# A change to a kernel

A Trainium2 kernel in raw Bass for eight cores. Each change is traced through the code before it is run; then its result is given, and at the end why.

## The inputs

From the reference program:

~~~python
D_MODEL = 4096
BATCH = 2
SEQ = 4096
DEPTH = 1
N_BRANCHES = 2
POOL_WIDTH = D_MODEL // 2
CONV_WIDTH = D_MODEL // 2
POOL_WINDOWS = (2, 4, 8, 16)
N_POOL_GROUPS = len(POOL_WINDOWS)
POOL_GROUP_DIM = POOL_WIDTH // N_POOL_GROUPS
CONV_K = 3
NORM_EPS = 1e-6
SPLIT_SIZES = (POOL_WIDTH, POOL_WIDTH, CONV_WIDTH, CONV_WIDTH, CONV_WIDTH, CONV_WIDTH,
               N_BRANCHES * D_MODEL)
PROJ_WIDTH = sum(SPLIT_SIZES)
SPLIT_POINTS = tuple(int(v) for v in np.cumsum(SPLIT_SIZES)[:-1])
def setup_inputs(seed: int = 0) -> dict:
    key = jax.random.key(seed)
    ks = jax.random.split(key, 11)
    d = D_MODEL
    x = jax.random.normal(ks[0], (BATCH, SEQ, d), jnp.float32)
    norm_w = 1.0 + 0.02 * jax.random.normal(ks[1], (DEPTH, d), jnp.float32)
    w_in = jax.random.normal(ks[2], (DEPTH, d, PROJ_WIDTH), jnp.float32) * d ** -0.5
    pool_w = jax.random.normal(ks[3], (DEPTH, N_POOL_GROUPS, POOL_GROUP_DIM, POOL_GROUP_DIM), jnp.float32) * POOL_GROUP_DIM ** -0.5
    pool_scale = 1.0 + 0.1 * jax.random.normal(ks[4], (DEPTH, POOL_WIDTH), jnp.float32)
    conv_w = jax.random.normal(ks[5], (DEPTH, CONV_K, CONV_WIDTH), jnp.float32) * CONV_K ** -0.5
    conv_b = 0.02 * jax.random.normal(ks[6], (DEPTH, CONV_WIDTH), jnp.float32)
    gate_b = 0.02 * jax.random.normal(ks[7], (DEPTH, N_BRANCHES, d), jnp.float32)
    w_branch = jax.random.normal(ks[8], (DEPTH, N_BRANCHES, POOL_WIDTH, d), jnp.float32) * POOL_WIDTH ** -0.5
    w_out = jax.random.normal(ks[9], (DEPTH, d, d), jnp.float32) * d ** -0.5
    final_norm_w = 1.0 + 0.02 * jax.random.normal(ks[10], (d,), jnp.float32)
    return {"x": x, "norm_w": norm_w, "w_in": w_in, "pool_w": pool_w,
            "pool_scale": pool_scale, "conv_w": conv_w, "conv_b": conv_b,
            "gate_b": gate_b, "w_branch": w_branch, "w_out": w_out,
            "final_norm_w": final_norm_w}
~~~

## The kernel

This version passes the check below. Parts that the changes do not touch are left out, as marked.

~~~python
import contextlib
import numpy as np
import concourse.bass as bass
import concourse.mybir as mybir
from concourse.bass_utils import run_bass_kernel_spmd
F32 = mybir.dt.float32
BF16 = mybir.dt.bfloat16
AF = mybir.ActivationFunctionType
ALU = mybir.AluOpType
NCORES = 8
D = 4096
TH = 512
T = 2 * TH
HALO = 16
TU = HALO + T
EPS = 1e-6
WINDOWS = (2, 4, 8, 16)
PC_NORMW = 0
PC_PSCALE = 32
PC_CW0 = 48
PC_CW1 = 64
PC_CW2 = 80
PC_CB = 96
PC_GB0 = 112
PC_GB1 = 144
PC_FNW = 176
NPRM = 208
M3, M1, M5, M7, M4, M6, M2 = range(7)
NT = 7
FIRST = 2
GROUPS = []
# ... lines 32 to 34 left out
        GROUPS += [("uc", _p), ("cc", _p), ("bc", _p), ("zc", _p)]
GROUPS += [("gt", _n) for _n in range(FIRST + 4, 29)] + [("gl", _n) for _n in (29, 30, 31)] + [("gh", _n) for _n in (29, 30, 31)]
NA = len(GROUPS)
GATES = [(_n % 2, _n // 2) for _n in range(32)]
BRANCHES = ([(0, 0), (0, 1), (1, 0), (1, 1)] + [(_n % 2, _n // 2) for _n in range(4, 28)]
            + [(0, 14), (0, 15), (1, 14), (1, 15)])
GROUPS += [("br", _n) for _n in range(32)]
NB = len(GROUPS)
GROUPS += [("wl", _n) for _n in range(3)] + [("wh", _n) for _n in range(3)] + [("wo", _n) for _n in range(3, 16)]
NG = len(GROUPS)
HALF_KINDS = ("gl", "gh", "br", "wl", "wh")
PLACE, TURN, BEFORE = [], [], []
# ... lines 47 to 57 left out
HALO_KINDS = ("up", "uc", "cc")
HALOS_BEFORE = [0]
for _k, _i in GROUPS:
    HALOS_BEFORE.append(HALOS_BEFORE[-1] + (_k in HALO_KINDS))
LEVELS_BEFORE = [0]
for _n in range(8):
    LEVELS_BEFORE.append(LEVELS_BEFORE[-1] + 2 * (_n // 2 + 1))
WIN_PAIRS = [g for g in GROUPS[:NA] if g[0] not in ("gl", "gh")] + [("gt", _n) for _n in (29, 30, 31)]
WIN_INDEX = {g: n for n, g in enumerate(WIN_PAIRS)}
WSLOT = 2048
RAW = {"22": 0, "21": 1, "12": 2, "11": 3}
RAW_ORDER = ("22", "21", "12", "11")
def has_halo(g):
    return GROUPS[g][0] in HALO_KINDS
def build_program():
    nc = bass.Bass("TRN2", target_bir_lowering=False)
    x_d = nc.dram_tensor("x", [16, 128, 4 * TH], F32, kind="ExternalInput").ap()
    xh_d = nc.dram_tensor("xh", [128, 32 * HALO], F32, kind="ExternalInput").ap()
    prm_d = nc.dram_tensor("prm", [128, NPRM], F32, kind="ExternalInput").ap()
    pos_d = nc.dram_tensor("pos", [128, 16], F32, kind="ExternalInput").ap()
    win_d = nc.dram_tensor("win", [len(WIN_PAIRS), 4, 128, 2048], F32, kind="ExternalInput").ap()
    pw_d = nc.dram_tensor("pw", [4, 128, 2048], F32, kind="ExternalInput").ap()
    wf_d = nc.dram_tensor("wf", [8, 128, 2048], F32, kind="ExternalInput").ap()
    wbr_d = nc.dram_tensor("wbr", [32, 4, 128, 1024], F32, kind="ExternalInput").ap()
    wo_d = nc.dram_tensor("wo", [16, 4, 128, 2048], F32, kind="ExternalInput").ap()
    out_d = nc.dram_tensor("outT", [16, 128, 4 * TH], F32, kind="ExternalOutput").ap()
    ys_d = nc.dram_tensor("ys_hold", [NT, 128, 16 * TH], BF16).ap()
    gate_d = nc.dram_tensor("gate_hold", [32, 128, 4 * TH], F32).ap()
    mg_d = nc.dram_tensor("mg_hold", [NT, 128, 16 * TH], BF16).ap()
    xn_d = nc.dram_tensor("xn_hold", [16, 128, 4 * TH], F32).ap()
    es = contextlib.ExitStack()
    with es:
        def sbuf(name, cols, dt):
            return es.enter_context(nc.sbuf_tensor(name, [128, cols], dt))
        AREA = 16 * NT * TH // 2
        WCOLS = 2 * TU
        BIG = sbuf("BIG", AREA + 2 * WCOLS, F32)
        WR = sbuf("WR", 11 * WSLOT, BF16)
        SV = sbuf("SV", 7 * TH, F32)
        PL = sbuf("PL", 8 * TH, BF16)
        STG = sbuf("STG", NT * TH, BF16)
        PW = sbuf("PW", 2048, BF16)
# ... lines 100 to 105 left out
        ps = [es.enter_context(nc.psum_tensor(f"ps{i}", [128, 512], F32)) for i in range(8)]
        def semaphore(name):
            return es.enter_context(nc.semaphore(name))
        def semaphores(names):
            return [semaphore(n) for n in names.split()]
        pe_prod, pe_h21, pe_h12, pe_halo, pe_mix, pe_hsum, pe_sums, pe_first, pe_fsum = semaphores(
            "pe_prod pe_h21 pe_h12 pe_halo pe_mix pe_hsum pe_sums pe_first pe_fsum")
        s3_copied, s1_copied, s4_copied, ha_copied, hb_copied = semaphores(
            "s3_copied s1_copied s4_copied ha_copied hb_copied")
        zp_silu, zc_silu, y_scaled, gate_sig, x_squared, xh_squared, hrs_root, rs_root, h_copied, first_sig = semaphores(
            "zp_silu zc_silu y_scaled gate_sig x_squared xh_squared hrs_root rs_root h_copied first_sig")
        xn_squared, frs_root = semaphores("xn_squared frs_root")
        t3_made, t1_made, t7_made, t4_made, t6_made = semaphores("t3_made t1_made t7_made t4_made t6_made")
        c12_made, d2_made, c11_made, c21_made, d1_made, c22_made = semaphores(
            "c12_made d2_made c11_made c21_made d1_made c22_made")
        ones_set, inv_min, inv_set, acc_made, hacc_made, mean_made, rs_made = semaphores(
            "ones_set inv_min inv_set acc_made hacc_made mean_made rs_made")
        hmean_made, hrs_made, h_raw, h_sums, hh_made = semaphores("hmean_made hrs_made h_raw h_sums hh_made")
        lvl_made, pl_made, t16_made, pl_fixed, pool_y, pool_tiles = semaphores(
            "lvl_made pl_made t16_made pl_fixed pool_y pool_tiles")
        cv_made, y_tap1, y_tap0, y_gated, conv_y, conv_tiles = semaphores(
            "cv_made y_tap1 y_tap0 y_gated conv_y conv_tiles")
        gh_made, xl_made, g_mul, m_raw, m_tiles = semaphores("gh_made xl_made g_mul m_raw m_tiles")
        xn_made, facc_made, fmean_made, frs_made, fin_made = semaphores("xn_made facc_made fmean_made frs_made fin_made")
        w_in = [semaphore(f"w{i}") for i in range(16)]
        pw_in, prm_in, pos_in, xh_in = semaphores("pw_in prm_in pos_in xh_in")
        x_in = [semaphore(f"x{i}") for i in range(16)]
        ys_out, mg_out, first_out = semaphores("ys_out mg_out first_out")
        gate_out = [semaphore(f"go{i}") for i in range(3)]
        gate_in = [semaphore(f"gi{i}") for i in range(4)]
        lo_in = [semaphore(f"lo{i}") for i in range(NT)]
        hi_in = [semaphore(f"hi{i}") for i in range(NT)]
        xr_in = [semaphore(f"xr{i}") for i in range(3)]
        xn_out = [semaphore(f"xo{i}") for i in range(3)]
        out_done = semaphore("out_done")
        block = es.enter_context(nc.Block())
        BIGb = BIG[:, :].bitcast(BF16)
        TILES = BIGb[:, 0:16 * NT * TH].rearrange("q (p t c) -> q p t c", p=16, t=NT)
        WA = BIG[:, AREA:AREA + WCOLS]
        WB = BIG[:, AREA + WCOLS:AREA + 2 * WCOLS]
        PLf = PL[:, :].bitcast(F32)
# ... lines 147 to 152 left out
        D2 = SV[:, 6 * TH:7 * TH]
        def tile(p, t):
            return BIGb[:, (p * NT + t) * TH:(p * NT + t + 1) * TH]
        def stg(t):
            return STG[:, t * TH:(t + 1) * TH]
        def raw(g, which, cols):
            at = (4 * (PLACE[g] // 2) + RAW[which]) * WSLOT + PLACE[g] % 2 * 1024
            return WR[:, at:at + cols]
        def shared(i, cols):
            return WR[:, (8 + i) * WSLOT:(8 + i) * WSLOT + cols]
        def wcols(g):
            return 1024 if GROUPS[g][0] in HALF_KINDS else 2048
        def weights(g, m):
            n = wcols(g)
            return {M3: shared(0, n), M1: shared(1, n), M4: shared(2, n), M5: raw(g, "22", n), M7: raw(g, "21", n),
                    M6: raw(g, "12", n), M2: raw(g, "11", n)}[m]
        def bank(g, name):
            return ps[4 * (g % 2) + "ABCD".index(name)]
        def halo_bank(g):
            return bank(g + 1, "B")
        def pcol(c):
            return prm[:, c:c + 1]
        def chunk(area, ch):
            return area[:, ch * T:(ch + 1) * T]
        def quadrant(area, th, ch):
            return area[:, ch * T + th * TH:ch * T + (th + 1) * TH]
        def padded(area, ch):
            return area[:, ch * TU:(ch + 1) * TU]
        def gate_area(n):
            return PLf if n < FIRST + 4 or n == 31 else WA if n % 2 == 0 else WB
        def gate_store(n):
            return (0, n - FIRST) if n < FIRST + 4 else (0, 4) if n == 31 else (1 + n % 2, (n - FIRST - 4) // 2)
        SHARED3 = WR[:, 8 * WSLOT:11 * WSLOT].rearrange("q (i c) -> q i c", i=3)[:, :, 1024:2048].bitcast(F32)
        PIECES = [WR[:, (8 + i) * WSLOT + 1024:(9 + i) * WSLOT].bitcast(F32) for i in range(3)] + [PWf[:, 512:1024]]
        GATE_BUF = [None, WB, WA, PLf]
        def gate_quadrant(n, th, ch):
            if n % 4 == 0:
                return PIECES[2 * ch + th]
            return quadrant(GATE_BUF[n % 4], th, ch)
        def gate_loaded(n):
            return (32 if n % 4 == 0 else 16) * (n // 4 + 1)
        XR = [WA, WB, PLf]
        def dest(g, th, ch):
            kind, n = GROUPS[g]
            if kind in ("up", "uc"):
                return padded(WA, ch)[:, HALO + th * TH:HALO + (th + 1) * TH]
            if kind in ("zp", "cc"):
                return quadrant(WB, th, ch)
            if kind in ("bc", "zc"):
                return quadrant(WA, th, ch)
            if kind in ("gt", "gl"):
                return quadrant(gate_area(n), th, ch)
            return {(0, 0): D2, (0, 1): S3[g % 2], (1, 0): S4[g % 2], (1, 1): S1[g % 2]}[th, ch]
        def pool_chunk(n, ch):
            return 4 * (n // 2) + n % 2 + 2 * ch
        def tensor_program(t):
            def bank_free(g, name):
                if g < 2:
                    t.wait_ge(first_sig, FIRST_OUT.index(4 * g + "ABCD".index(name)) + 1)
                    return
                t.wait_ge({"A": c22_made, "B": d2_made, "C": c11_made, "D": c21_made}[name], g - 1)
                kind, n = GROUPS[g - 2]
                if kind == "zp":
                    t.wait_ge(pool_y, 4 * (n + 1))
            def activations(g, m):
                kind, n = GROUPS[g]
                if g == 0:
                    t.wait_ge(h_sums, 16 * 5)
                    t.wait_ge(h_copied, 16 * 2)
                elif kind == "br":
                    t.wait_ge((lo_in if BRANCHES[n][0] == 0 else hi_in)[m], 16)
                elif kind == "wl":
                    t.wait_ge(lo_in[m], 32)
                elif kind == "wh":
                    t.wait_ge(hi_in[m], 32)
            def operand(g, m, k):
                kind, n = GROUPS[g]
                upper = kind in ("gh", "wh") or kind == "br" and BRANCHES[n][0] == 1
                return tile(8 * upper + k, m)
            def product(g, m, name, fresh, halo=None):
                K = wcols(g) // 128
                w = weights(g, m)
                activations(g, m)
                ins = None
                for k in range(K):
                    if GROUPS[g][0] == "wh" and k == K - 1 and m == M3:
                        t.wait_ge(m_tiles, 16)
                    if halo is not None:
                        which, ch, first, made = halo
# ... lines 242 to 247 left out
                    ins = t.matmul(bank(g, name)[:, 0:TH], w[:, k * 128:(k + 1) * 128], operand(g, m, k),
                                   start=fresh and k == 0, stop=k == K - 1, skip_group_check=not fresh)
                ins.then_inc(pe_prod, 1)
            def loaded(g, which):
                t.wait_ge(w_in[4 * PLACE[g] + RAW[which]], 16 * TURN[g])
# ... lines 253 to 330 left out
        SQ = [PLf[:, 0:T], PLf[:, T:2 * T]]
        XP = [BIG[:, p * 4 * TH:(p + 1) * 4 * TH] for p in range(16)]
        ACC = SV[:, 0:T]
        RSA = SV[:, 2 * TH:4 * TH]
        RSB = SV[:, 4 * TH:6 * TH]
        HX = STGf[:, 2 * TH:3 * TH]
        HSQ = STGf[:, 0:TH]
        HRS = D2[:, 0:64]
        HRAW = [PL[:, 0:4 * TH], PL[:, 4 * TH:8 * TH]]
        FIRST_OUT = [0, 5, 2, 1, 3, 4, 6, 7]
        FIRST_SEM = [0, 1, 2, 3, 8, 9, 10, 11]
        FACC = [STGf[:, 0:TH], STGf[:, TH:2 * TH]]
        FSQ = STGf[:, 2 * TH:3 * TH]
        FRS = STGf[:, 0:T]
        FROOT = SV[:, 0:T]
        def scalar_program(a):
# ... lines 347 to 364 left out
            for p in range(16):
                a.wait_ge(h_raw, 2 * (p + 1))
                a.activation(out=tile(p, M3), in_=HRAW[p % 2][:, 0:TH], func=AF.Copy).then_inc(h_copied, 1)
                a.activation(out=tile(p, M4), in_=HRAW[p % 2][:, 3 * TH:4 * TH], func=AF.Copy).then_inc(h_copied, 1)
            a.wait_ge(h_copied, 16 * 2)
            a.wait_ge(h_sums, 16 * 5)
            a.wait_ge(pe_first, 16)
            for b in FIRST_OUT:
                n, ch, th = b // 4, b // 2 % 2, b % 2
                br, m = GATES[n]
                a.activation(out=quadrant((PLf, WB)[n], th, ch), in_=ps[b][:, 0:TH], func=AF.Sigmoid,
                             bias=pcol((PC_GB0, PC_GB1)[br] + m + 16 * ch)).then_inc(first_sig, 1)
            def copies_free(g):
                if g < 2:
# ... lines 379 to 382 left out
                if kind == "gh":
                    a.wait_ge(gh_made, 4 * (n - 28))
                elif kind == "br":
                    a.wait_ge(g_mul, 4 * (n + 1))
                elif kind == "wl":
                    a.wait_ge(xl_made, 4 * (n + 1))
                elif kind in ("wh", "wo"):
                    a.wait_ge(xn_made, 4 * (n + 1))
                else:
                    a.wait_ge(c22_made, g - 1)
            def functions(g):
                kind, n = GROUPS[g]
                if kind == "zp":
                    a.wait_ge(c22_made, g + 1)
                    for ch in range(2):
                        a.activation(out=chunk(WB, ch), in_=chunk(WB, ch), func=AF.Silu).then_inc(zp_silu, 1)
                elif kind == "cc":
                    a.wait_ge(cv_made, 6 * (n + 1))
# ... lines 401 to 404 left out
                elif kind == "zc":
                    a.wait_ge(c22_made, g + 1)
                    for ch in range(2):
                        a.activation(out=chunk(WA, ch), in_=chunk(WA, ch), func=AF.Silu).then_inc(zc_silu, 1)
                elif kind in ("gt", "gh"):
                    br, m = GATES[n]
                    if kind == "gt":
                        a.wait_ge(c22_made, g + 1)
                    else:
                        a.wait_ge(gh_made, 4 * (n - 28))
                    for ch in range(2):
                        area = chunk(gate_area(n), ch)
                        a.activation(out=area, in_=area, func=AF.Sigmoid,
                                     bias=pcol((PC_GB0, PC_GB1)[br] + m + 16 * ch)).then_inc(gate_sig, 1)
                elif kind in ("wh", "wo"):
                    for i in range(4):
# ... lines 421 to 430 left out
            for g in range(NG):
# ... lines 432 to 440 left out
                if has_halo(g):
# ... lines 442 to 452 left out
                    for ch, copied in ((0, ha_copied), (1, hb_copied)):
                        to = hc[:, ch * HALO:(ch + 1) * HALO] if kind == "cc" else padded(WA, ch)[:, 0:HALO]
                        a.activation(out=to, in_=halo_bank(g)[:, ch * HALO:(ch + 1) * HALO],
                                     func=AF.Copy).then_inc(copied, 1)
                a.wait_ge(pe_prod, NT * g + M4 + 1)
                a.activation(out=S4[i], in_=bank(g, "D")[:, 0:TH], func=AF.Copy).then_inc(s4_copied, 1)
            functions(NG - 1)
            a.wait_ge(fmean_made, 2)
            a.activation(out=FROOT, in_=FRS, func=AF.Sqrt).then_inc(frs_root, 1)
        def vector_program(v):
            def add(out, in0, in1):
                return v.tensor_tensor(out=out, in0=in0, in1=in1, op=ALU.add)
            def sub(out, in0, in1):
                return v.tensor_tensor(out=out, in0=in0, in1=in1, op=ALU.subtract)
            def mul(out, in0, in1):
                return v.tensor_tensor(out=out, in0=in0, in1=in1, op=ALU.mult)
            def loaded(g, which):
                v.wait_ge(w_in[4 * PLACE[g] + RAW[which]], 16 * TURN[g])
            def sums_first(g):
                n = wcols(g)
                if GROUPS[g] == ("wo", 3):
                    v.wait_ge(m_raw, 64)
                loaded(g, "22")
                loaded(g, "12")
                if g:
                    v.wait_ge(pe_prod, NT * (g - 1) + M3 + 1)
                sub(shared(0, n), raw(g, "12", n), raw(g, "22", n)).then_inc(t3_made, 1)
                loaded(g, "11")
                if g:
                    v.wait_ge(pe_prod, NT * (g - 1) + M1 + 1)
                add(shared(1, n), raw(g, "11", n), raw(g, "22", n)).then_inc(t1_made, 1)
            def sum_t4(g):
                n = wcols(g)
                loaded(g, "21")
                if g:
                    v.wait_ge(pe_prod, NT * (g - 1) + M4 + 1)
                sub(shared(2, n), raw(g, "21", n), raw(g, "11", n)).then_inc(t4_made, 1)
            def sum_t7(g):
                n = wcols(g)
                if has_halo(g):
                    v.wait_ge(pe_h21, HALOS_BEFORE[g] + 1)
                add(raw(g, "21", n), raw(g, "21", n), raw(g, "22", n)).then_inc(t7_made, 1)
            def sum_t6(g):
                n = wcols(g)
                if has_halo(g):
                    v.wait_ge(pe_h12, HALOS_BEFORE[g] + 1)
                add(raw(g, "12", n), raw(g, "11", n), raw(g, "12", n)).then_inc(t6_made, 1)
            def area_free(g):
                kind, n = GROUPS[g]
                if kind == "up" and n == 0:
                    v.wait_ge(h_raw, 32)
                elif kind == "up" and n % 2 or kind == "zp" and n % 2 == 0 or kind == "uc" and n % 2 == 0:
                    v.wait_ge(pl_fixed, 2 * (n if kind == "up" else n + 2))
                elif kind == "up" or kind in ("uc", "cc") and n % 2:
                    v.wait_ge(conv_y, 4 * n)
                elif kind == "zp":
                    v.wait_ge(pool_y, 4 * n)
                elif kind == "cc":
                    v.wait_ge(pool_y, 4 * (n + 2))
                elif kind == "bc":
                    v.wait_ge(y_tap0, 2 * (n + 1))
                elif kind == "zc":
                    v.wait_ge(y_gated, 2 * (n + 1))
                elif kind in ("gt", "gl"):
                    buf, before = gate_store(n)
                    if before:
                        v.wait_ge(gate_out[buf], 16 * before)
                    elif n >= FIRST + 4:
                        v.wait_ge(conv_y, 32)
                elif kind == "gh" and n > 29:
                    v.wait_ge(gh_made, 4 * (n - 29))
                elif kind == "br" and n == 0:
                    v.wait_ge(gh_made, 12)
                elif kind == "br":
                    v.wait_ge(g_mul, 4 * n)
                elif kind == "wl" and n == 0:
                    v.wait_ge(g_mul, 4 * 32)
                elif kind == "wl":
                    v.wait_ge(xl_made, 4 * n)
                elif kind == "wh" and n == 0:
                    v.wait_ge(xl_made, 12)
                elif kind in ("wh", "wo"):
                    v.wait_ge(xn_made, 4 * n)
            def c12(g):
                area_free(g)
                v.wait_ge(s3_copied, g + 1)
                v.wait_ge(pe_prod, NT * g + M5 + 1)
                add(dest(g, 0, 1), bank(g, "B")[:, 0:TH], S3[g % 2]).then_inc(c12_made, 1)
            def c11(g):
                v.wait_ge(s4_copied, g + 1)
                v.tensor_tensor(out=D2, in0=S4[g % 2], in1=bank(g, "B")[:, 0:TH], op=ALU.subtract).then_inc(d2_made, 1)
                v.wait_ge(pe_prod, NT * g + M7 + 1)
                v.wait_ge(d2_made, g + 1)
                add(dest(g, 0, 0), bank(g, "C")[:, 0:TH], D2).then_inc(c11_made, 1)
            def c21_c22(g):
                v.wait_ge(pe_prod, NT * g + M2 + 1)
                v.wait_ge(s1_copied, g + 1)
                v.tensor_tensor(out=S1[g % 2], in0=S1[g % 2], in1=bank(g, "D")[:, 0:TH],
                                op=ALU.subtract).then_inc(d1_made, 1)
                add(dest(g, 1, 0), bank(g, "D")[:, 0:TH], S4[g % 2]).then_inc(c21_made, 1)
                v.wait_ge(d1_made, g + 1)
                add(dest(g, 1, 1), bank(g, "A")[:, 0:TH], S1[g % 2]).then_inc(c22_made, 1)
            def tiles_of(dst, made):
                add(dst(M1), dst(M3), dst(M4))
                add(dst(M5), dst(M3), dst(M7))
                add(dst(M2), dst(M6), dst(M4))
                sub(dst(M7), dst(M7), dst(M4))
                sub(dst(M6), dst(M6), dst(M3)).then_inc(made, 1)
            RAW_TILE = {(0, 0): M3, (0, 1): M7, (1, 0): M6, (1, 1): M4}
            def up_pool(g, n):
                G = n // 2
# ... lines 564 to 573 left out
                for ch in range(2):
                    if n or ch:
                        v.wait_ge(pl_fixed, 2 * n + ch)
                    U = padded(WA, ch)
# ... lines 578 to 595 left out
            def stg_free(n):
                if n:
                    v.wait_ge(ys_out, 16 * n)
            def zp_y(n):
                stg_free(4 * (n // 2) + n % 2)
                v.wait_ge(zp_silu, 2 * (n + 1))
                for i in range(4):
                    ch, th = i // 2, i % 2
                    v.wait_ge(pe_mix, 4 * n + i + 1)
                    v.scalar_tensor_tensor(out=stg(RAW_TILE[th, ch]), in0=bank(GROUPS.index(("zp", n)), "BCDA"[i])[:, 0:TH],
                                           scalar=pcol(PC_PSCALE + pool_chunk(n, ch)), in1=quadrant(WB, th, ch),
                                           op0=ALU.mult, op1=ALU.mult).then_inc(pool_y, 1)
            def zp_tiles(n):
                v.wait_ge(pool_y, 4 * (n + 1))
                tiles_of(stg, pool_tiles)
            def cc_v(g, n):
                v.wait_ge(c22_made, g + 1)
                for ch in range(2):
                    for th in range(2):
                        V = padded(WA, ch)[:, HALO + th * TH:HALO + (th + 1) * TH]
                        mul(V, V, quadrant(WB, th, ch)).then_inc(cv_made, 1)
                    v.wait_ge((ha_copied, hb_copied)[ch], HALOS_BEFORE[g] + 1)
                    Vh = padded(WA, ch)[:, 0:HALO]
                    mul(Vh, Vh, hc[:, ch * HALO:(ch + 1) * HALO]).then_inc(cv_made, 1)
            def cc_taps(n):
                for tap, col, made in ((1, PC_CW1, y_tap1), (2, PC_CW0, y_tap0)):
                    for ch in range(2):
                        c = n + 8 * ch
                        if tap == 1:
                            v.wait_ge(y_scaled, 2 * n + ch + 1)
                            v.wait_ge(cv_made, 6 * (n + 1))
                        else:
                            v.wait_ge(y_tap1, 2 * n + ch + 1)
                        v.scalar_tensor_tensor(out=chunk(WB, ch), in0=padded(WA, ch)[:, HALO - tap:TU - tap],
                                               scalar=pcol(col + c), in1=chunk(WB, ch), op0=ALU.mult,
                                               op1=ALU.add).then_inc(made, 1)
            def bc_gate(g, n):
                v.wait_ge(c22_made, g + 1)
                v.wait_ge(y_tap0, 2 * (n + 1))
                for ch in range(2):
                    mul(chunk(WB, ch), chunk(WB, ch), chunk(WA, ch)).then_inc(y_gated, 1)
            def zc_y(n):
                stg_free(4 * (n // 2) + 2 + n % 2)
                v.wait_ge(y_gated, 2 * (n + 1))
                for ch in range(2):
                    v.wait_ge(zc_silu, 2 * n + ch + 1)
                    for th in range(2):
                        mul(stg(RAW_TILE[th, ch]), quadrant(WB, th, ch), quadrant(WA, th, ch)).then_inc(conv_y, 1)
            def zc_tiles(n):
                v.wait_ge(conv_y, 4 * (n + 1))
                tiles_of(stg, conv_tiles)
            def gate_add(g, n):
                v.wait_ge(c22_made, g + 1)
                for th in range(2):
                    for ch in range(2):
                        q = quadrant(gate_area(n), th, ch)
                        add(q, q, dest(g, th, ch)).then_inc(gh_made, 1)
            def br_gate(g, n):
                br, m = BRANCHES[n]
                v.wait_ge(gate_in[n % 4], gate_loaded(n))
                v.wait_ge(c22_made, g + 1)
                for th in range(2):
                    for ch in range(2):
                        q = gate_quadrant(n, th, ch)
                        mul(q, q, dest(g, th, ch)).then_inc(g_mul, 1)
                if br == 0:
                    return
                n0 = BRANCHES.index((0, m))
                dst = stg
                if m == 15:
                    v.wait_ge(pe_prod, NT * NB)
                    def dst(t):
                        return tile(15, t)
                if m == 0:
                    v.wait_ge(ys_out, 16 * 16)
                elif m < 15:
                    v.wait_ge(mg_out, 16 * m)
                v.wait_ge(g_mul, 4 * (n + 1))
                for th in range(2):
                    for ch in range(2):
                        add(dst(RAW_TILE[th, ch]), gate_quadrant(n0, th, ch), gate_quadrant(n, th, ch)).then_inc(m_raw, 1)
                v.wait_ge(m_raw, 4 * (m + 1))
                tiles_of(dst, m_tiles)
            def wo_add(g, n):
                v.wait_ge(xr_in[n % 3], 16 * (n // 3 + 1))
                v.wait_ge(c22_made, g + 1)
                for ch in range(2):
                    for th in range(2):
                        q = quadrant(XR[n % 3], th, ch)
                        add(q, q, dest(g, th, ch)).then_inc(xl_made if GROUPS[g][0] == "wl" else xn_made, 1)
            def wo_squares(n):
                for i in range(4):
                    ch, th = i // 2, i % 2
                    k = 4 * n + i
                    v.wait_ge(xn_squared, k + 1)
                    if k < 2:
                        v.sem_inc(facc_made, 1)
                        continue
                    v.wait_ge(facc_made, k)
                    add(FACC[th], FACC[th], FSQ).then_inc(facc_made, 1)
            def first_use(g):
                kind, n = GROUPS[g]
# ... lines 698 to 709 left out
                    br_gate(g, n)
                elif kind == "gh":
                    gate_add(g, n)
                elif kind in ("wl", "wh", "wo"):
                    wo_add(g, n)
            def second_use(g):
                kind, n = GROUPS[g]
                if kind == "zp":
                    zp_tiles(n)
                elif kind == "zc":
                    zc_tiles(n)
                elif kind in ("wh", "wo"):
                    wo_squares(n)
# ... lines 723 to 731 left out
            for i in range(5):
                half = 256 >> i
                v.wait_ge(hacc_made, i + 1)
                add(HSQ[:, 0:half], HSQ[:, 0:half], HSQ[:, half:2 * half]).then_inc(hacc_made, 1)
            v.wait_ge(pe_hsum, 1)
            v.tensor_scalar(out=HRS[:, 0:16], in0=ps[2][:, 0:HALO], scalar1=1.0 / D, scalar2=EPS, op0=ALU.mult,
                            op1=ALU.add).then_inc(hmean_made, 1)
            v.wait_ge(hrs_root, 1)
            v.reciprocal(out=HRS[:, 32:48], in_=HRS[:, 16:32]).then_inc(hrs_made, 1)
# ... lines 741 to 761 left out
            for p in range(16):
                H = HRAW[p % 2]
# ... lines 764 to 821 left out
        FINAL_ORDER = [13, 14, 15] + list(range(13))
        def final_area(n):
            if n >= 13:
                return XR[n % 3]
            if n < 2:
                return WR[:, 4 * n * 1024:4 * (n + 1) * 1024].bitcast(F32)
            return BIG[:, (n - 2) * 4 * TH:(n - 1) * 4 * TH]
        def sync_program(s):
# ... lines 830 to 832 left out
            for p in range(16):
                s.dma_start(out=XP[p], in_=x_d[p]).then_inc(x_in[p], 16)
            s.wait_ge(first_sig, 8)
            for n in range(FIRST):
                br, m = GATES[n]
                s.dma_start(out=gate_d[2 * m + br], in_=(PLf, WB)[n][:, 0:4 * TH]).then_inc(first_out, 16)
            def gate_away(n):
                br, m = GATES[n]
                s.wait_ge(gate_sig, 2 * (n + 1 - FIRST))
                s.dma_start(out=gate_d[2 * m + br], in_=gate_area(n)[:, 0:4 * TH]).then_inc(
                    gate_out[gate_store(n)[0]], 16)
            STG3 = STG[:, :].rearrange("q (t c) -> q t c", t=NT)
            for kind, n in GROUPS[:NA]:
                if kind == "zp" or kind == "zc":
                    c = n if kind == "zp" else 8 + n
                    s.wait_ge(pool_tiles if kind == "zp" else conv_tiles, n + 1)
                    s.dma_start(out=ys_d[:, :, c * TH:(c + 1) * TH].rearrange("t q c -> q t c"),
                                in_=STG3).then_inc(ys_out, 16)
                elif kind == "gt":
                    gate_away(n)
            def residual(n):
                s.dma_start(out=XR[n % 3][:, 0:4 * TH], in_=x_d[n]).then_inc(xr_in[n % 3], 16)
            def gates_back(n):
                br, m = BRANCHES[n]
                if n % 4:
                    s.dma_start(out=GATE_BUF[n % 4][:, 0:4 * TH], in_=gate_d[2 * m + br]).then_inc(gate_in[n % 4], 16)
                    return
                g4 = gate_d[2 * m + br].rearrange("q (i c) -> q i c", i=4)
                s.dma_start(out=SHARED3, in_=g4[:, 0:3]).then_inc(gate_in[0], 16)
                s.dma_start(out=PIECES[3], in_=g4[:, 3]).then_inc(gate_in[0], 16)
            def at_group(kind, n):
                return NT * GROUPS.index((kind, n))
            s.wait_ge(pe_mix, 32)
            s.wait_ge(pe_prod, at_group("gl", 29))
            s.wait_ge(gate_out[0], 16 * 4)
            gates_back(0)
            s.wait_ge(ys_out, 16 * 16)
            for m in range(NT):
                s.wait_ge(pe_prod, at_group("gl", 31) + m + 1)
                s.dma_start(out=TILES[:, 0:8, m], in_=ys_d[m][:, 0:8 * TH].rearrange("q (p c) -> q p c", p=8)).then_inc(
                    lo_in[m], 16)
            gate_away(29)
            s.wait_ge(gate_out[2], 16 * 12)
            gates_back(1)
            gate_away(30)
            s.wait_ge(gate_out[1], 16 * 13)
            gates_back(2)
            for m in range(NT):
                s.wait_ge(pe_prod, at_group("gh", 31) + m + 1)
                s.dma_start(out=TILES[:, 8:16, m],
                            in_=ys_d[m][:, 8 * TH:16 * TH].rearrange("q (p c) -> q p c", p=8)).then_inc(hi_in[m], 16)
            gate_away(31)
            s.wait_ge(gate_out[0], 16 * 5)
            gates_back(3)
            def merged_out(m):
                s.wait_ge(m_tiles, m + 1)
                s.dma_start(out=mg_d[:, :, m * TH:(m + 1) * TH].rearrange("t q c -> q t c"), in_=STG3).then_inc(mg_out, 16)
            for m in range(14):
                merged_out(m)
                for n in range(4, 32):
                    if BRANCHES[n - 4][1] == m:
                        gates_back(n)
            s.wait_ge(mg_out, 16 * 14)
            for m in range(NT):
                s.wait_ge(pe_prod, NT * (NA + 29) + m + 1)
                s.dma_start(out=TILES[:, 0:8, m], in_=mg_d[m][:, 0:8 * TH].rearrange("q (p c) -> q p c", p=8)).then_inc(
                    lo_in[m], 16)
            merged_out(14)
            residual(0)
            s.wait_ge(mg_out, 16 * 15)
            for m in range(NT):
                s.wait_ge(pe_prod, NT * (NB - 1) + m + 1)
                s.dma_start(out=TILES[:, 8:15, m],
                            in_=mg_d[m][:, 8 * TH:15 * TH].rearrange("q (p c) -> q p c", p=7)).then_inc(hi_in[m], 16)
            s.wait_ge(m_tiles, 16)
            residual(1)
            residual(2)
            for n in range(13):
                s.wait_ge(xn_made, 4 * (n + 1))
                s.wait_ge(xn_squared, 4 * (n + 1))
                s.dma_start(out=xn_d[n], in_=XR[n % 3][:, 0:4 * TH]).then_inc(xn_out[n % 3], 16)
                s.wait_ge(xn_out[n % 3], 16 * (n // 3 + 1))
                residual(n + 3)
            s.wait_ge(pe_prod, NT * (NG - 1))
            for n in range(2):
                s.dma_start(out=final_area(n), in_=xn_d[n]).then_inc(x_in[n], 16)
            s.wait_ge(pe_prod, NT * NG)
            for n in range(2, 13):
                s.dma_start(out=final_area(n), in_=xn_d[n]).then_inc(x_in[n], 16)
            for i, n in enumerate(FINAL_ORDER):
                s.wait_ge(fin_made, 2 * (i + 1))
# ... lines 924 to 970 left out
def _columns(kind, n):
    if kind in ("up", "zp"):
        a = 4 * (n // 2) + n % 2
        a, b = a, a + 2
        return (a, b) if kind == "up" else (16 + a, 16 + b)
    if kind in ("uc", "bc", "cc", "zc"):
        base = {"uc": 32, "bc": 48, "cc": 64, "zc": 80}[kind]
        return base + n, base + n + 8
    br, m = GATES[n]
    return 96 + 32 * br + m, 96 + 32 * br + m + 16
def _blocks(w, lo, hi, a, b):
    out = []
    for rows in (lo, hi):
        for c in (a, b):
            out.append(np.concatenate([w[r * 128:(r + 1) * 128, c * 128:(c + 1) * 128] for r in rows], axis=1))
    return np.stack(out)
def _prep_inputs(x, norm_w, w_in, pool_w, pool_scale, conv_w, conv_b, gate_b, w_branch, w_out, final_norm_w):
    f = np.float32
    x = np.asarray(x, f)
    B, S, _ = x.shape
    xf = x.reshape(B * S, D)
    per_core = (B * S) // NCORES
    def colmat(v, n):
        return np.asarray(v, f).reshape(n, 128).T
# ... lines 995 to 1004 left out
    lo, hi = list(range(16)), list(range(16, 32))
# ... lines 1006 to 1016 left out
    wbr = np.stack([_blocks(wb[0], pool_lo, pool_hi, m, m + 16) if br == 0 else
                    _blocks(wb[1], list(range(8)), list(range(8, 16)), m, m + 16) for br, m in BRANCHES])
    wout = np.asarray(w_out[0], f)
    wo = np.stack([_blocks(wout, lo, hi, m, m + 16) for m in range(16)])
    in_maps = []
    for c in range(NCORES):
        t0 = c * per_core
# ... lines 1024 to 1033 left out
_NC_CACHE = {}
def kernel(x, norm_w, w_in, pool_w, pool_scale, conv_w, conv_b, gate_b, w_branch, w_out, final_norm_w):
    in_maps, (B, S) = _prep_inputs(x, norm_w, w_in, pool_w, pool_scale, conv_w, conv_b, gate_b, w_branch, w_out,
                                   final_norm_w)
    if "nc" not in _NC_CACHE:
        _NC_CACHE["nc"] = build_program()
    nc = _NC_CACHE["nc"]
    res = run_bass_kernel_spmd(nc, in_maps, core_ids=list(range(NCORES)))
    outs = []
    for c in range(NCORES):
        o = np.asarray(res.results[c]["outT"]).reshape(16, 128, 2, T)
        outs.append(o.transpose(3, 2, 0, 1).reshape(T, D))
    return np.concatenate(outs, axis=0).reshape(B, S, D).astype(np.float32)
~~~

## The check

Each version is built for the chip and then run in the instruction-level simulator with its race detector on. The run must end, and the outputs must be finite and agree with the reference within bounds. A version can fail by a data race, a semaphore race, a deadlock, NaN or inf, wrong values, a read of memory that it has not written, or a refusal by the build. The simulator fills memory that was never written with NaN and refuses most reads of bytes that still belong to an earlier tile. The race detector takes semaphore waits and drains, with what follows from them, as order. Queue order serves between TensorE's matmuls and transposes, except in the row-tile case below; on another engine it does not order a compute instruction's write after an earlier compute instruction's read, whatever the distance. It also counts as data races, when nothing orders them, two engines on one PSUM bank and 32-partition quadrant, reads included; two matmuls from different row tiles of one tiling mode into one bank and quadrant; and two Pool instructions in which different Q7 cores both read or both write the same 16 partitions, the cores being counted from each operand's start partition. A wait on an engine's compute instruction covers its earlier compute instructions. Most reads of SBUF or PSUM bytes last written under another tensor's name are refused, padding included.

## Change 1, to the kernel above

~~~diff
--- before.py
+++ after.py
@@ -35,9 +35,11 @@
         GROUPS += [("uc", _p), ("cc", _p), ("bc", _p), ("zc", _p)]
 GROUPS += [("gt", _n) for _n in range(FIRST + 4, 29)] + [("gl", _n) for _n in (29, 30, 31)] + [("gh", _n) for _n in (29, 30, 31)]
 NA = len(GROUPS)
-GATES = [(_n % 2, _n // 2) for _n in range(32)]
-BRANCHES = ([(0, 0), (0, 1), (1, 0), (1, 1)] + [(_n % 2, _n // 2) for _n in range(4, 28)]
-            + [(0, 14), (0, 15), (1, 14), (1, 15)])
+GATES = [(_n % 2, _n // 2) for _n in range(4, 32)] + [(1, 1), (0, 0), (0, 1), (1, 0)]
+BRANCHES = ([(0, 0), (0, 1), (1, 0), (1, 1)] + [(_n % 2, _n // 2) for _n in range(4, 26)]
+            + [(0, 13), (0, 14), (0, 15), (1, 13), (1, 14), (1, 15)])
+SLOT = list(range(16))
+SLOT[6], SLOT[13], SLOT[7], SLOT[14] = 13, 6, 14, 7
 GROUPS += [("br", _n) for _n in range(32)]
 NB = len(GROUPS)
 GROUPS += [("wl", _n) for _n in range(3)] + [("wh", _n) for _n in range(3)] + [("wo", _n) for _n in range(3, 16)]
@@ -125,7 +127,7 @@
             "lvl_made pl_made t16_made pl_fixed pool_y pool_tiles")
         cv_made, y_tap1, y_tap0, y_gated, conv_y, conv_tiles = semaphores(
             "cv_made y_tap1 y_tap0 y_gated conv_y conv_tiles")
-        gh_made, xl_made, g_mul, m_raw, m_tiles = semaphores("gh_made xl_made g_mul m_raw m_tiles")
+        gh_made, xh_made, g_mul, m_raw, m_tiles = semaphores("gh_made xh_made g_mul m_raw m_tiles")
         xn_made, facc_made, fmean_made, frs_made, fin_made = semaphores("xn_made facc_made fmean_made frs_made fin_made")
         w_in = [semaphore(f"w{i}") for i in range(16)]
         pw_in, prm_in, pos_in, xh_in = semaphores("pw_in prm_in pos_in xh_in")
@@ -184,14 +186,14 @@
             return (0, n - FIRST) if n < FIRST + 4 else (0, 4) if n == 31 else (1 + n % 2, (n - FIRST - 4) // 2)
         SHARED3 = WR[:, 8 * WSLOT:11 * WSLOT].rearrange("q (i c) -> q i c", i=3)[:, :, 1024:2048].bitcast(F32)
         PIECES = [WR[:, (8 + i) * WSLOT + 1024:(9 + i) * WSLOT].bitcast(F32) for i in range(3)] + [PWf[:, 512:1024]]
-        GATE_BUF = [None, WB, WA, PLf]
+        GATE_BUF = [WB, WA, PLf]
         def gate_quadrant(n, th, ch):
-            if n % 4 == 0:
+            if n % 4 == 3:
                 return PIECES[2 * ch + th]
             return quadrant(GATE_BUF[n % 4], th, ch)
         def gate_loaded(n):
-            return (32 if n % 4 == 0 else 16) * (n // 4 + 1)
-        XR = [WA, WB, PLf]
+            return 32 * (n // 4 + 1) if n % 4 == 3 else 16 * (n // 4)
+        XR = [WB, PLf, WA]
         def dest(g, th, ch):
             kind, n = GROUPS[g]
             if kind in ("up", "uc"):
@@ -202,6 +204,8 @@
                 return quadrant(WA, th, ch)
             if kind in ("gt", "gl"):
                 return quadrant(gate_area(n), th, ch)
+            if kind == "wl":
+                return quadrant(XR[n], th, ch)
             return {(0, 0): D2, (0, 1): S3[g % 2], (1, 0): S4[g % 2], (1, 1): S1[g % 2]}[th, ch]
         def pool_chunk(n, ch):
             return 4 * (n // 2) + n % 2 + 2 * ch
@@ -235,6 +239,8 @@
                 activations(g, m)
                 ins = None
                 for k in range(K):
+                    if GROUPS[g][0] == "wl" and k == K - 2 and m == M3:
+                        t.wait_ge(m_tiles, 15)
                     if GROUPS[g][0] == "wh" and k == K - 1 and m == M3:
                         t.wait_ge(m_tiles, 16)
                     if halo is not None:
@@ -384,9 +390,9 @@
                     a.wait_ge(gh_made, 4 * (n - 28))
                 elif kind == "br":
                     a.wait_ge(g_mul, 4 * (n + 1))
-                elif kind == "wl":
-                    a.wait_ge(xl_made, 4 * (n + 1))
-                elif kind in ("wh", "wo"):
+                elif kind == "wh":
+                    a.wait_ge(xh_made, 4 * (n + 1))
+                elif kind == "wo":
                     a.wait_ge(xn_made, 4 * (n + 1))
                 else:
                     a.wait_ge(c22_made, g - 1)
@@ -471,7 +477,7 @@
             def sums_first(g):
                 n = wcols(g)
                 if GROUPS[g] == ("wo", 3):
-                    v.wait_ge(m_raw, 64)
+                    v.wait_ge(xn_made, 12)
                 loaded(g, "22")
                 loaded(g, "12")
                 if g:
@@ -526,12 +532,12 @@
                 elif kind == "br":
                     v.wait_ge(g_mul, 4 * n)
                 elif kind == "wl" and n == 0:
-                    v.wait_ge(g_mul, 4 * 32)
-                elif kind == "wl":
-                    v.wait_ge(xl_made, 4 * n)
-                elif kind == "wh" and n == 0:
-                    v.wait_ge(xl_made, 12)
-                elif kind in ("wh", "wo"):
+                    v.wait_ge(m_raw, 64)
+                elif kind == "wh" and n:
+                    v.wait_ge(xh_made, 4 * n)
+                elif kind == "wo" and n == 3:
+                    v.wait_ge(xh_made, 12)
+                elif kind == "wo":
                     v.wait_ge(xn_made, 4 * n)
             def c12(g):
                 area_free(g)
@@ -652,7 +658,10 @@
                         add(q, q, dest(g, th, ch)).then_inc(gh_made, 1)
             def br_gate(g, n):
                 br, m = BRANCHES[n]
-                v.wait_ge(gate_in[n % 4], gate_loaded(n))
+                if n < 3:
+                    v.wait_ge(gate_sig, 2 * (29 + n + 1 - FIRST))
+                else:
+                    v.wait_ge(gate_in[n % 4], gate_loaded(n))
                 v.wait_ge(c22_made, g + 1)
                 for th in range(2):
                     for ch in range(2):
@@ -662,13 +671,13 @@
                     return
                 n0 = BRANCHES.index((0, m))
                 dst = stg
-                if m == 15:
-                    v.wait_ge(pe_prod, NT * NB)
+                if m >= 13:
+                    v.wait_ge(pe_prod, NT * (NB if m == 15 else GROUPS.index(("br", BRANCHES.index((0, 15)))) + 1))
                     def dst(t):
-                        return tile(15, t)
-                if m == 0:
+                        return tile(SLOT[m], t)
+                elif m == 0:
                     v.wait_ge(ys_out, 16 * 16)
-                elif m < 15:
+                else:
                     v.wait_ge(mg_out, 16 * m)
                 v.wait_ge(g_mul, 4 * (n + 1))
                 for th in range(2):
@@ -677,12 +686,24 @@
                 v.wait_ge(m_raw, 4 * (m + 1))
                 tiles_of(dst, m_tiles)
             def wo_add(g, n):
-                v.wait_ge(xr_in[n % 3], 16 * (n // 3 + 1))
+                v.wait_ge(xr_in[n % 3], 16 * (n // 3))
                 v.wait_ge(c22_made, g + 1)
                 for ch in range(2):
                     for th in range(2):
                         q = quadrant(XR[n % 3], th, ch)
-                        add(q, q, dest(g, th, ch)).then_inc(xl_made if GROUPS[g][0] == "wl" else xn_made, 1)
+                        add(q, q, dest(g, th, ch)).then_inc(xn_made, 1)
+            def wh_add(g, n):
+                v.wait_ge(c22_made, g + 1)
+                for ch in range(2):
+                    for th in range(2):
+                        q = quadrant(XR[n], th, ch)
+                        add(q, q, dest(g, th, ch)).then_inc(xh_made, 1)
+                v.wait_ge(gate_in[3], 32 * (8 + n + 1))
+                for ch in range(2):
+                    for th in range(2):
+                        q = quadrant(XR[n], th, ch)
+                        v.wait_ge(xh_made, 4 * n + 2 * ch + th + 1)
+                        add(q, q, PIECES[2 * ch + th]).then_inc(xn_made, 1)
             def wo_squares(n):
                 for i in range(4):
                     ch, th = i // 2, i % 2
@@ -710,7 +731,9 @@
                     br_gate(g, n)
                 elif kind == "gh":
                     gate_add(g, n)
-                elif kind in ("wl", "wh", "wo"):
+                elif kind == "wh":
+                    wh_add(g, n)
+                elif kind == "wo":
                     wo_add(g, n)
             def second_use(g):
                 kind, n = GROUPS[g]
@@ -841,6 +864,12 @@
                 s.wait_ge(gate_sig, 2 * (n + 1 - FIRST))
                 s.dma_start(out=gate_d[2 * m + br], in_=gate_area(n)[:, 0:4 * TH]).then_inc(
                     gate_out[gate_store(n)[0]], 16)
+            def block_out(n):
+                s.wait_ge(xn_made, 4 * (n + 1))
+                s.wait_ge(xn_squared, 4 * (n + 1))
+                s.dma_start(out=xn_d[n], in_=XR[n % 3][:, 0:4 * TH]).then_inc(xn_out[n % 3], 16)
+                s.wait_ge(xn_out[n % 3], 16 * (n // 3 + 1))
+                residual(n + 3)
             STG3 = STG[:, :].rearrange("q (t c) -> q t c", t=NT)
             for kind, n in GROUPS[:NA]:
                 if kind == "zp" or kind == "zc":
@@ -852,67 +881,62 @@
                     gate_away(n)
             def residual(n):
                 s.dma_start(out=XR[n % 3][:, 0:4 * TH], in_=x_d[n]).then_inc(xr_in[n % 3], 16)
+            def pieces_in(src):
+                four = src.rearrange("q (i c) -> q i c", i=4)
+                s.dma_start(out=SHARED3, in_=four[:, 0:3]).then_inc(gate_in[3], 16)
+                s.dma_start(out=PIECES[3], in_=four[:, 3]).then_inc(gate_in[3], 16)
             def gates_back(n):
                 br, m = BRANCHES[n]
-                if n % 4:
+                if n % 4 == 3:
+                    pieces_in(gate_d[2 * m + br])
+                else:
                     s.dma_start(out=GATE_BUF[n % 4][:, 0:4 * TH], in_=gate_d[2 * m + br]).then_inc(gate_in[n % 4], 16)
-                    return
-                g4 = gate_d[2 * m + br].rearrange("q (i c) -> q i c", i=4)
-                s.dma_start(out=SHARED3, in_=g4[:, 0:3]).then_inc(gate_in[0], 16)
-                s.dma_start(out=PIECES[3], in_=g4[:, 3]).then_inc(gate_in[0], 16)
             def at_group(kind, n):
                 return NT * GROUPS.index((kind, n))
-            s.wait_ge(pe_mix, 32)
-            s.wait_ge(pe_prod, at_group("gl", 29))
-            s.wait_ge(gate_out[0], 16 * 4)
-            gates_back(0)
             s.wait_ge(ys_out, 16 * 16)
             for m in range(NT):
                 s.wait_ge(pe_prod, at_group("gl", 31) + m + 1)
                 s.dma_start(out=TILES[:, 0:8, m], in_=ys_d[m][:, 0:8 * TH].rearrange("q (p c) -> q p c", p=8)).then_inc(
                     lo_in[m], 16)
-            gate_away(29)
-            s.wait_ge(gate_out[2], 16 * 12)
-            gates_back(1)
-            gate_away(30)
-            s.wait_ge(gate_out[1], 16 * 13)
-            gates_back(2)
+            s.wait_ge(pe_mix, 32)
+            s.wait_ge(gate_out[1], 16 * 12)
+            gates_back(3)
             for m in range(NT):
                 s.wait_ge(pe_prod, at_group("gh", 31) + m + 1)
                 s.dma_start(out=TILES[:, 8:16, m],
                             in_=ys_d[m][:, 8 * TH:16 * TH].rearrange("q (p c) -> q p c", p=8)).then_inc(hi_in[m], 16)
-            gate_away(31)
-            s.wait_ge(gate_out[0], 16 * 5)
-            gates_back(3)
             def merged_out(m):
                 s.wait_ge(m_tiles, m + 1)
-                s.dma_start(out=mg_d[:, :, m * TH:(m + 1) * TH].rearrange("t q c -> q t c"), in_=STG3).then_inc(mg_out, 16)
-            for m in range(14):
-                merged_out(m)
+                s.dma_start(out=mg_d[:, :, SLOT[m] * TH:(SLOT[m] + 1) * TH].rearrange("t q c -> q t c"),
+                            in_=STG3).then_inc(mg_out, 16)
+            def gates_behind(m):
                 for n in range(4, 32):
                     if BRANCHES[n - 4][1] == m:
                         gates_back(n)
-            s.wait_ge(mg_out, 16 * 14)
+            for m in range(13):
+                merged_out(m)
+                gates_behind(m)
+            s.wait_ge(mg_out, 16 * 13)
             for m in range(NT):
-                s.wait_ge(pe_prod, NT * (NA + 29) + m + 1)
-                s.dma_start(out=TILES[:, 0:8, m], in_=mg_d[m][:, 0:8 * TH].rearrange("q (p c) -> q p c", p=8)).then_inc(
+                s.wait_ge(pe_prod, at_group("br", BRANCHES.index((0, 15))) + m + 1)
+                s.dma_start(out=TILES[:, 0:6, m], in_=mg_d[m][:, 0:6 * TH].rearrange("q (p c) -> q p c", p=6)).then_inc(
                     lo_in[m], 16)
-            merged_out(14)
-            residual(0)
-            s.wait_ge(mg_out, 16 * 15)
+            s.wait_ge(m_tiles, 14)
+            gates_behind(13)
             for m in range(NT):
                 s.wait_ge(pe_prod, NT * (NB - 1) + m + 1)
                 s.dma_start(out=TILES[:, 8:15, m],
                             in_=mg_d[m][:, 8 * TH:15 * TH].rearrange("q (p c) -> q p c", p=7)).then_inc(hi_in[m], 16)
             s.wait_ge(m_tiles, 16)
-            residual(1)
-            residual(2)
-            for n in range(13):
-                s.wait_ge(xn_made, 4 * (n + 1))
-                s.wait_ge(xn_squared, 4 * (n + 1))
-                s.dma_start(out=xn_d[n], in_=XR[n % 3][:, 0:4 * TH]).then_inc(xn_out[n % 3], 16)
-                s.wait_ge(xn_out[n % 3], 16 * (n // 3 + 1))
-                residual(n + 3)
+            for n in range(3):
+                if n:
+                    s.wait_ge(xn_made, 4 * n)
+                pieces_in(x_d[n])
+                if n:
+                    block_out(n - 1)
+            block_out(2)
+            for n in range(3, 13):
+                block_out(n)
             s.wait_ge(pe_prod, NT * (NG - 1))
             for n in range(2):
                 s.dma_start(out=final_area(n), in_=xn_d[n]).then_inc(x_in[n], 16)
@@ -1017,7 +1041,8 @@
     wbr = np.stack([_blocks(wb[0], pool_lo, pool_hi, m, m + 16) if br == 0 else
                     _blocks(wb[1], list(range(8)), list(range(8, 16)), m, m + 16) for br, m in BRANCHES])
     wout = np.asarray(w_out[0], f)
-    wo = np.stack([_blocks(wout, lo, hi, m, m + 16) for m in range(16)])
+    merged = [SLOT.index(k) for k in range(16)]
+    wo = np.stack([_blocks(wout, merged, [k + 16 for k in merged], m, m + 16) for m in range(16)])
     in_maps = []
     for c in range(NCORES):
         t0 = c * per_core
~~~

### Trace

1. The diff, hunk by hunk.
 - `GATES` is rotated by four entries. `BRANCHES` ends in three m at a time. `SLOT` swaps 6 with 13 and 7 with 14.
 - `xl_made` becomes `xh_made`.
 - `GATE_BUF` becomes [WB, WA, PLf], `PIECES` serve n % 4 == 3, `gate_loaded` gets new counts, and `XR` is [WB, PLf, WA].
 - `dest` sends "wl" results straight into `XR[n]`.
 - `product` gets a wait on `m_tiles` 15 for "wl".
 - `copies_free`, `sums_first` and `area_free` change their waits for wl, wh and wo.
 - `br_gate`: branches 0 to 2 wait on `gate_sig`; m >= 13 writes `tile(SLOT[m], t)`.
 - `wo_add` gets new `xr_in` counts, and `wh_add` is new.
 - Sync program: `block_out`, `pieces_in`, `gates_behind`, a new order of loads, no stores of gates 29 to 31.
 - `wo` rows are permuted on the host.

2. Gates kept on chip. `GATES[n]` for n = 0..27 is (n % 2, (n + 4) // 2), so m runs 2..15. Then 28 is (1,1), 29 is (0,0), 30 is (0,1) and 31 is (1,0). `gate_area(29)` is WB, 30 is WA, 31 is PLf. Branches 0, 1, 2 are (0,0), (0,1), (1,0) and read `GATE_BUF` WB, WA, PLf, so each meets its own gate. The wait `2 * (29 + n + 1 - FIRST)` is 56, 58, 60; gates 2 to 29 give 28 * 2 = 56. These counts agree.

3. Branch 3 is (1,1), which is gate 28, stored from WA on `gate_out[1]`. Even gates 6..28 make 12 stores, and the sync program waits `gate_out[1], 16 * 12` before `gates_back(3)`. The pieces lie in the upper halves of the shared slots and in PW. Those halves were last used by "gt" 28; the preceding loop waits for all seven products of gl 31, and `pe_mix` 32 covers PW's readers. Reads and writes of these bytes are ordered.

4. Stores of gates 2..5: has the removed `s.wait_ge(gate_out[0], 16 * 4)` left a DRAM read unordered? `area_free` for gl 31 has buffer (0, 4) and waits `gate_out[0]` 64 on the vector engine. The first later load of such a gate, `gates_back(4)`, follows `s.wait_ge(m_tiles, 1)`, which comes after that vector wait. Likewise gl 29 waits `gate_out[2]` 176, and the odd gates 7..27 are 11 stores. The order holds through the vector engine.

5. The branch list in numbers. Indices 0..3 are (0,0), (0,1), (1,0), (1,1). `range(4, 26)` gives indices 4..25, m = 2..12. Then 26 = (0,13), 27 = (0,14), 28 = (0,15), 29 = (1,13), 30 = (1,14), 31 = (1,15).

6. Which gates come back, and when? `gates_behind(m)` calls `gates_back(n)` for n in 4..31 with `BRANCHES[n - 4][1] == m`.
 - m = 0: n - 4 is 0 or 2, so n = 4 and 6.
 - m = 1: n = 5 and 7.
 - m = 2: n = 8 and 9.
 - m = 7: n - 4 is 14 or 15, so n = 18 and 19.
 - m = 12: n - 4 is 24 or 25, so n = 28 and 29.
 - m = 13: n - 4 is 26 or 29; 26 gives n = 30, and 29 would give 33, outside the range.
 - m = 14: n - 4 = 27 gives n = 31.

7. The calls: `for m in range(13):` runs `gates_behind` for 0..12, and after `s.wait_ge(m_tiles, 14)` there is `gates_behind(13)`. Is there a call with 14? The printed lines after it are the loads of `TILES[:, 8:15, m]`, then `s.wait_ge(m_tiles, 16)`, then `pieces_in(x_d[n])`. None loads gate 31. In the earlier version index 27 was (1,13), so n = 31 came behind m = 13, inside `range(14)`; the new tail moved it to m = 14.

8. What does branch 31 wait for? `br_gate` runs `v.wait_ge(gate_in[n % 4], gate_loaded(n))`, with 31 % 4 = 3 and `32 * (31 // 4 + 1)` = 256. Increments on `gate_in[3]` before then: `pieces_in` for n = 3, 7, 11, 15, 19, 23, 27, which is seven times 32 = 224. The next 32 comes from `pieces_in(x_d[0])`, behind `s.wait_ge(m_tiles, 16)`.

9. Can `m_tiles` reach 16 otherwise? It is incremented once per `tiles_of(dst, m_tiles)`, at the end of each br == 1 branch; the sixteenth is branch 31, m = 15, after the wait of step 8. So the vector engine waits for 256 with the semaphore at 224, and the sync program waits for 16 with `m_tiles` at 15. Lines of the vector and sync programs and `weights_in` are partly left out, but the diff leaves the unseen ones as they were. In the old code the counts on each `gate_in` were exactly met by the printed `gates_back`, with old n = 3, 7, ..., 31 and n = 0, 4, ..., 28, so no unseen line adds to it.

10. Is branch 31 reached? The sync program's wait on m_tiles 14 is met at branch 29. `gates_back(30)` fills PLf and raises `gate_in[2]` to 112, which is 16 * 7 as branch 30 asks. Branches 28 and 29 have `gate_in[0]` and `gate_in[1]` at 112 from `gates_behind(12)`. For m = 13 and 14 the vector engine waits for all products through branch 28, after which only upper tiles are read, so writing tiles 6 and 7 is free. `mg_out` 13 is met because only m = 0..12 are stored. The tensor products of branch 31 use upper tiles still loaded, so the sync program passes its `pe_prod` waits and stops at `m_tiles` 16.

11. The remaining places. `SLOT` puts m = 6 and 7 in stored columns 13 and 14, and the 7-column load at 8 fetches m = 8..12, 6, 7, matching the permuted `wo` rows. `lo_in` reaches 32 for "wl", and tile 6 is guarded by `m_tiles` 15. For `wo_add`, n = 3 expects `xr_in[0]` 16, met by `block_out(0)` calling `residual(3)`. In `wh_add`, 32 * (8 + n + 1) = 288 presumes eight gate loads; with seven it would also be short. Whether unseen lines still name `xl_made` cannot be read.

12. Weighing. The missing load of gate 31 is on every schedule and stops vector and sync against each other at branch 31, before any output is written. Earlier accesses examined are ordered by waits. The forecast is a deadlock, with `gate_in[3]` stuck at 224 of 256.

Verdict before the run: it deadlocks (chance of passing: 3 in 100).

### Result

The version deadlocked.

~~~text
DeadlockException: Deadlock detected!
simulate(): machine quiescent with 5 timeline(s) still parked — deadlock:
  Core 0: DVE waits for SP, SP waits for DVE.
  Core 0: DVE is stuck at I-22708 (EventSemaphore, just before kernel.py:474): gi3 (Sem216) is 224 and must be >= 256. SP I-23820 (DMACopy, kernel.py:886) would add 16, but comes 1 instruction after I-23819, where SP is stuck; 5 more instructions would add to it.
  Core 0: SP is stuck at I-23819 (EventSemaphore, just before kernel.py:886): m_tiles (Sem165) is 15 and must be >= 16. DVE I-22725 (TensorTensor, kernel.py:472) would add 1, but comes 17 instructions after I-22708, where DVE is stuck.
  Core 0: PE is stuck at I-14684 (EventSemaphore, just before kernel.py:254): t3_made (Sem126) is 114 and must be >= 115. DVE I-22733 (TensorTensor, kernel.py:472) would add 1, but comes 25 instructions after I-22708, where DVE is stuck; 17 more instructions would add to it.
  Core 0: ACT is stuck at I-17920 (EventSemaphore, just before kernel.py:441): g_mul (Sem163) is 124 and must be >= 128. DVE I-22710 (TensorTensor, kernel.py:474) would add 1, but comes 2 instructions after I-22708, where DVE is stuck; 3 more instructions would add to it.
  Core 0: PL is stuck at I-24904 (EventSemaphore, just before kernel.py:969): pe_prod (Sem100) is 798 and must be >= 802. PE I-14695 (Matmult, kernel.py:254) would add 1, but comes 11 instructions after I-14684, where PE is stuck; 125 more instructions would add to it.
~~~

## Trying a fix

Steps 7 to 9 found it: DVE holds at gi3 224 of 256, SP at m_tiles 15 of 16. Gate 31 needs `gates_behind(14)` once m_tiles is 15. Behind it, `sums_first` for wo 3 awaits xn_made 12 before `wh_add` of wh 2 can supply it, so residual adds must move earlier.

~~~diff
--- before.py
+++ after.py
@@ -391,7 +391,5 @@
                 elif kind == "br":
                     a.wait_ge(g_mul, 4 * (n + 1))
-                elif kind == "wh":
-                    a.wait_ge(xh_made, 4 * (n + 1))
-                elif kind == "wo":
+                elif kind in ("wh", "wo"):
                     a.wait_ge(xn_made, 4 * (n + 1))
                 else:
@@ -478,5 +476,5 @@
                 n = wcols(g)
                 if GROUPS[g] == ("wo", 3):
-                    v.wait_ge(xn_made, 12)
+                    v.wait_ge(xh_made, 12)
                 loaded(g, "22")
                 loaded(g, "12")
@@ -534,9 +532,5 @@
                 elif kind == "wl" and n == 0:
                     v.wait_ge(m_raw, 64)
-                elif kind == "wh" and n:
-                    v.wait_ge(xh_made, 4 * n)
-                elif kind == "wo" and n == 3:
-                    v.wait_ge(xh_made, 12)
-                elif kind == "wo":
+                elif kind == "wo" or kind == "wh" and n:
                     v.wait_ge(xn_made, 4 * n)
             def c12(g):
@@ -687,5 +681,6 @@
                 tiles_of(dst, m_tiles)
             def wo_add(g, n):
-                v.wait_ge(xr_in[n % 3], 16 * (n // 3))
+                if n >= 3:
+                    v.wait_ge(xr_in[n % 3], 16 * (n // 3))
                 v.wait_ge(c22_made, g + 1)
                 for ch in range(2):
@@ -693,16 +688,11 @@
                         q = quadrant(XR[n % 3], th, ch)
                         add(q, q, dest(g, th, ch)).then_inc(xn_made, 1)
-            def wh_add(g, n):
+            def wl_add(g, n):
                 v.wait_ge(c22_made, g + 1)
-                for ch in range(2):
-                    for th in range(2):
-                        q = quadrant(XR[n], th, ch)
-                        add(q, q, dest(g, th, ch)).then_inc(xh_made, 1)
                 v.wait_ge(gate_in[3], 32 * (8 + n + 1))
                 for ch in range(2):
                     for th in range(2):
                         q = quadrant(XR[n], th, ch)
-                        v.wait_ge(xh_made, 4 * n + 2 * ch + th + 1)
-                        add(q, q, PIECES[2 * ch + th]).then_inc(xn_made, 1)
+                        add(q, q, PIECES[2 * ch + th]).then_inc(xh_made, 1)
             def wo_squares(n):
                 for i in range(4):
@@ -732,7 +722,7 @@
                 elif kind == "gh":
                     gate_add(g, n)
-                elif kind == "wh":
-                    wh_add(g, n)
-                elif kind == "wo":
+                elif kind == "wl":
+                    wl_add(g, n)
+                elif kind in ("wh", "wo"):
                     wo_add(g, n)
             def second_use(g):
@@ -924,4 +914,6 @@
             s.wait_ge(m_tiles, 14)
             gates_behind(13)
+            s.wait_ge(m_tiles, 15)
+            gates_behind(14)
             for m in range(NT):
                 s.wait_ge(pe_prod, NT * (NB - 1) + m + 1)
@@ -931,10 +923,7 @@
             for n in range(3):
                 if n:
-                    s.wait_ge(xn_made, 4 * n)
+                    s.wait_ge(xh_made, 4 * n)
                 pieces_in(x_d[n])
-                if n:
-                    block_out(n - 1)
-            block_out(2)
-            for n in range(3, 13):
+            for n in range(13):
                 block_out(n)
             s.wait_ge(pe_prod, NT * (NG - 1))
~~~

Gate 31 follows the last read of branch 27's pieces, bringing gi3 to 256; the residuals then bring 288, 320 and 352. Each residual is added at wl, before wo 3 overwrites the pieces, and xn_made again marks the final wh add. The message's instruction distances place c12 of wl 0 directly before `sums_first` of wl 1, which exposes the second deadlock. The main risk is the left-out squares or loop order, so a pass is likely, not sure. Chance of passing: 84 in 100.

The patched version passed the check.

The patch cures the missing load; the simulator passed, and no chip was used. It also moves `block_out(0)` behind the third `pieces_in`, where `block_out(1)` stood already. The moved residual adds were not tested apart from that load. That `sums_first` for wo 3 precedes `wh_add` of wh 2 was inferred from the message's instruction distances, the loop being left out, so "exposes the second deadlock" is likely, not proven.

## Why change 1 failed

The rule comes from the code. A gate may be loaded once the branch four places earlier has given up its buffer, and `gates_behind(m)` issues the load only if it is called with that branch's m. Before the change index 27 was (1, 13), inside `range(14)`, which protected the filter.

The second rule: a wait must not stand in an engine's stream ahead of the same engine's instruction that meets it. That change 1 breaks it too is likely only, because the loop is left out. The old wait in `sums_first` was on `m_raw`, met in branch 31, groups earlier.

A chip would hang on the missing load too, since the Trainium skill lists an unsatisfiable set of semaphore waits among the causes of hangs; not run there.

The trace in hindsight. The forecast was right, by the real cause. Steps 6 to 9 decided it.

Two phrases are false. The first is in step 1: "`GATES` is rotated by four entries". A rotation would end (0,0), (1,0), (0,1), (1,1); the list ends (1,1), (0,0), (0,1), (1,0), as step 2 then sets down correctly. The second is in step 4: `gates_back(4)` is not the first load of one of gates 2 to 5, for branch 4 is (0, 2), which is gate 0; the first is `gates_back(6)`, branch (0, 3), gate 2. That load too follows the wait on `m_tiles` 1, so the order found there for gates 2 to 5 holds.

The second shortfall in step 11 holds for the failing version: `wh_add` asks 288 where seven gate loads and one x load give 256. The patched version supplies the eighth gate load, so its 288 in `wl_add` is met. The trace did not examine the new `xn_made` 12 wait in `sums_first`, the likely second deadlock.

The result shows that `gate_in[3]` had no unseen increments, which settles step 9. Step 11 left open whether unseen lines name `xl_made`; the deadlock run built, so no executed line does.

To carry over. When a change regroups a table that also decides when a load is issued, list for each entry the call that issues it, and check that no key falls outside the calls made and that each semaphore count still sums to what its waiter asks. Where a wait is given a new count, check that the same engine does not supply that count only later in its own stream.
